# A change to a kernel

A Trainium2 kernel in raw Bass. Each change is traced through the code before it is run; then its result is given, and at the end why.

## The inputs

From the reference program:

~~~python
D_MODEL = 1024
BATCH = 1
SEQ = 256
DEPTH = 2
D_MIX = D_MODEL
DIFF_HEADS = 4
DIFF_QK_DIM = D_MIX // 16
DIFF_V_DIM = 2 * DIFF_QK_DIM
RET_HEADS = 4
RET_K_DIM = D_MIX // 16
RET_V_DIM = D_MIX // 8
D_FF = ((8 * D_MODEL // 3 + 255) // 256) * 256
Q_BLOCK = 128
RET_CHUNK = 128
NORM_EPS = 1e-6
HALF_STEP = 0.5
LAMBDA_INIT_STD = 0.1
DIFF_QK_W = DIFF_HEADS * 2 * DIFF_QK_DIM
DIFF_V_W = DIFF_HEADS * DIFF_V_DIM
RET_QK_W = RET_HEADS * RET_K_DIM
RET_V_W = RET_HEADS * RET_V_DIM
IN_COLS = 2 * DIFF_QK_W + DIFF_V_W + 2 * RET_QK_W + 2 * RET_V_W
OUT_ROWS = DIFF_V_W + RET_V_W
kernel_name = 'hymba_diffattn_retention_macaron'
_drawn_inputs = setup_inputs
def setup_inputs(seed: int = 0) -> dict:
    key = jax.random.key(seed)
    ks = jax.random.split(key, 20)
    f32 = jnp.float32
    def normal(k, shape, scale):
        return jax.random.normal(k, shape, f32) * scale
    def gain(k, shape):
        return 1.0 + 0.02 * jax.random.normal(k, shape, f32)
    return {
        'x': normal(ks[0], (BATCH, SEQ, D_MODEL), 1.0),
        'norm_ffn1': gain(ks[1], (DEPTH, D_MODEL)),
        'w1_gate': normal(ks[2], (DEPTH, D_MODEL, D_FF), D_MODEL ** -0.5),
        'w1_up': normal(ks[3], (DEPTH, D_MODEL, D_FF), D_MODEL ** -0.5),
        'w1_down': normal(ks[4], (DEPTH, D_FF, D_MODEL), D_FF ** -0.5),
        'norm_mix': gain(ks[5], (DEPTH, D_MODEL)),
        'w_in': normal(ks[6], (DEPTH, D_MODEL, IN_COLS), D_MODEL ** -0.5),
        'lambda_q1': normal(ks[7], (DEPTH, DIFF_QK_DIM), LAMBDA_INIT_STD),
        'lambda_k1': normal(ks[8], (DEPTH, DIFF_QK_DIM), LAMBDA_INIT_STD),
        'lambda_q2': normal(ks[9], (DEPTH, DIFF_QK_DIM), LAMBDA_INIT_STD),
        'lambda_k2': normal(ks[10], (DEPTH, DIFF_QK_DIM), LAMBDA_INIT_STD),
        'diff_subln': gain(ks[11], (DEPTH, DIFF_V_DIM)),
        'w_out': normal(ks[12], (DEPTH, OUT_ROWS, D_MODEL), OUT_ROWS ** -0.5),
        'norm_ffn2': gain(ks[13], (DEPTH, D_MODEL)),
        'w2_gate': normal(ks[14], (DEPTH, D_MODEL, D_FF), D_MODEL ** -0.5),
        'w2_up': normal(ks[15], (DEPTH, D_MODEL, D_FF), D_MODEL ** -0.5),
        'w2_down': normal(ks[16], (DEPTH, D_FF, D_MODEL), D_FF ** -0.5),
        'norm_final': gain(ks[17], (D_MODEL,)),
    }
def setup_inputs(seed=0):
    import zlib
    import numpy as np
    out = dict(_drawn_inputs(seed))
    spreads = {}
    factors = {'norm_ffn1': 3.58,
     'lambda_q2': 4.459,
     'diff_subln': 13.26,
     'norm_ffn2': 5.569,
     'norm_final': 8.251}
    for name, (base, spread) in spreads.items():
        noise = np.random.default_rng([zlib.crc32(name.encode()), seed]).standard_normal(out[name].shape)
        drawn = base * np.exp(spread * noise) if base else spread * noise
        out[name] = __import__('jax').numpy.asarray(drawn.astype(out[name].dtype))
    for name, factor in factors.items():
        out[name] = (out[name] * factor).astype(out[name].dtype)
    return out
~~~

## The kernel

This version passes the check below. Parts that the changes do not touch are left out, as marked.

~~~python
from contextlib import ExitStack
import numpy as np
import concourse.bass as bass
from concourse import mybir
F32 = mybir.dt.float32
F32R = mybir.dt.float32r
BF16 = mybir.dt.bfloat16
ALU = mybir.AluOpType
ACT = mybir.ActivationFunctionType
P = 128
D, SEQ, DEPTH = 1024, 256, 2
TT = SEQ // P
KT = D // P
F = ((8 * D // 3 + 255) // 256) * 256
CH = 256
STEPS = F // CH
HEADS = 4
QK = D // 16
V = 2 * QK
EPS = 1e-6
MASKED = -3.0e38
SCALE = QK ** -0.5
PIECE = 2048
RAW, SLOTS = 3, 6
AHEAD = 2
FFN_PIECES = 3 * STEPS
PROJ = 6
MIX_PIECES = 2 * (PROJ - 1) + 4 + 4
MIX0 = FFN_PIECES
FFN2 = MIX0 + MIX_PIECES
LP = FFN2 + FFN_PIECES
assert LP % SLOTS == 0 and STEPS % 2 == 1
LOOPED = (STEPS - 3) // 2
W0 = 2 * (PROJ - 1) + 4
SLOPES = [2.0 ** (-8.0 * (h + 1) / HEADS) for h in range(HEADS)]
LOG_DECAY = [float(np.log(1.0 - 2.0 ** (-5.0 - h))) for h in range(HEADS)]
LAM_INIT = [0.8 - 0.6 * float(np.exp(-0.3 * l)) for l in range(DEPTH)]
def build(nc, x_in, norm_ffn1, w1_gate, w1_up, w1_down, norm_mix, w_in, lam_q1, lam_k1, lam_q2, lam_k2,
          subln, w_out, norm_ffn2, w2_gate, w2_up, w2_down, norm_final, out):
    ctx = ExitStack()
    with ctx:
        def sb(name, shape, dt=F32):
            return ctx.enter_context(nc.sbuf_tensor(name, shape, dt))
        def sem(name):
            return ctx.enter_context(nc.semaphore(name))
# ... lines 46 to 52 left out
        aT_hi = sb("aT_hi", [P, 4, SEQ], F32R)
        aT_lo = sb("aT_lo", [P, 4, SEQ], F32R)
# ... lines 55 to 57 left out
        hidden = hid[:, 512:1024].rearrange("p (t n) -> p t n", t=TT)
# ... lines 59 to 62 left out
        qT = sb("qT", [P, HEADS, SEQ])
        kT = sb("kT", [P, HEADS, SEQ])
        rT = sb("rT", [P, 4, SEQ])
        bias8 = sb("bias8", [P, HEADS, SEQ])
        decay = sb("decay", [P, HEADS, SEQ])
        ident = sb("ident", [P, P])
        lams = qT[:, 0:2, :].rearrange("p a (b n) -> p (a b) n", b=2)
        gsub2 = sb("gsub2", [P, DEPTH, V])
        gsub = sb("gsub", [P, V])
        st = sb("st", [P, 64])
        ssq, rstd, tmp = st[:, 0:2], st[:, 2:4], st[:, 4:8]
        neg_half = st[:, 8:12]
        lam_dot, lam_exp, neg_init, neg_lam = st[:, 12:16], st[:, 16:20], st[:, 20:22], st[:, 22:23]
# ... lines 76 to 80 left out
        def z(h, c, a, b):
            o = ((h % 2) * 2 + c) * 384
            return wide[:, :, :].rearrange("p t n -> p (t n)")[:, o + a:o + b]
        def probsT(h, a, b):
            t = (qT, kT)[h % 2]
            return t[:, 2 * (h // 2):2 * (h // 2) + 2, :].rearrange("p a n -> p (a n)")[:, a:b]
        def retT(h, a, b):
            t = hid[:, :] if h < 2 else rqk[:, :, :].rearrange("p t n -> p (t n)")
            return t[:, (h % 2) * 384 + a:(h % 2) * 384 + b]
        acc = [ctx.enter_context(nc.psum_tensor(f"acc{i}", [P, 512], F32)) for i in range(4)]
        gu = [ctx.enter_context(nc.psum_tensor(f"gu{i}", [P, 512], F32)) for i in range(2)]
        tp = [ctx.enter_context(nc.psum_tensor(f"tp{i}", [P, 512], F32)) for i in range(2)]
# ... lines 93 to 99 left out
        slot_free = sem("slot_free")
        acc_ready, x_new, xg_ready, sq_done, rstd_done, xT_psum, xT_hi_done, xT_lo_done = (
            sem(n) for n in ("acc_ready", "x_new", "xg_ready", "sq_done", "rstd_done", "xT_psum", "xT_hi_done", "xT_lo_done"))
        rstd_tmp, normed = sem("rstd_tmp"), sem("normed")
        gu_ready, silu_done, hidden_done, hT_psum, hT_hi_done, hT_lo_done = (
            sem(n) for n in ("gu_ready", "silu_done", "hidden_done", "hT_psum", "hT_hi_done", "hT_lo_done"))
        proj_ready, proj_read = sem("proj_ready"), sem("proj_read")
        qkT_psum, qkT_done = sem("qkT_psum"), sem("qkT_done")
        scores_ready, max_done, negmax_done, exp_done, rec_steps, probs_part, probs_done = (
            sem(n) for n in ("scores_ready", "max_done", "negmax_done", "exp_done", "rec_steps", "probs_part", "probs_done"))
        probsT_psum, probsT_done, pv_ready, o_sq_done, o_rstd_done, o_done = (
            sem(n) for n in ("probsT_psum", "probsT_done", "pv_ready", "o_sq_done", "o_rstd_done", "o_done"))
        ret_ready, retT_done, ro_ready, ro_sq_done, ro_rstd_done, ro_done = (
# ... lines 113 to 117 left out
        PHASES = 3
        @block.sync
        def _(sp):
            sp.sem_inc(lo_done, RAW)
            sp.dma_start(x[:, 0, :], x_in[0, 0:P, :]).then_inc(x_loaded[0], 16)
            def load(layer, it, pos, srcs, n=PIECE):
                sp.wait_ge(lo_done, LP * layer + SLOTS * it + pos + 1)
                dst = raw[:, pos % RAW, 0:n]
                for half, src in enumerate(srcs):
                    if len(srcs[0].shape) == 3 and srcs[0].shape[1] == 4:
                        d = dst.rearrange("p (k g n) -> p k g n", k=4, g=2)[:, :, half, :]
                    else:
                        d = dst[:, half * n // 2:(half + 1) * n // 2]
                        if len(src.shape) == 3:
                            d = d.rearrange("p (k n) -> p k n", k=src.shape[1])
                    sp.dma_start(d, src).then_inc(raw_loaded[pos % RAW], 16)
            def ffn(layer, base, wg, wu, wd):
                def load_gu(it, pos, j):
                    for h in range(2):
                        rows = [w[layer, h * 512:(h + 1) * 512, bass.ds(j * CH, CH)].rearrange("(k p) n -> p k n", p=P)
                                for w in (wg, wu)]
                        load(layer, it, base + pos + h, rows)
                def load_down(it, pos, j):
                    load(layer, it, base + pos, [wd[layer, bass.ds(j * CH + k * P, P), :] for k in range(2)])
                load_gu(0, 0, 0)
                load_gu(0, 2, 1)
                load_down(0, 4, 0)
                with sp.Fori(0, LOOPED) as it:
                    for u in range(2):
                        load_gu(it, 5 + 3 * u, 2 * it + 2 + u)
                        load_down(it, 7 + 3 * u, 2 * it + 1 + u)
                e = FFN_PIECES - 4
                load_gu(0, e, STEPS - 1)
                load_down(0, e + 2, STEPS - 2)
                load_down(0, e + 3, STEPS - 1)
# ... lines 153 to 172 left out
        def _(pool):
            def load_gain(src):
                pool.dma_start(gain[:, :], src.partition_broadcast(P)).then_inc(gain_loaded, 16)
            def entry(q, tt):
                pool.wait_ge(sq_done, TT * q + tt + 1)
                nc.gpsimd.tensor_scalar(tmp[:, tt:tt + 1], ssq[:, tt:tt + 1], 1.0 / D, EPS, ALU.mult, ALU.add).then_inc(rstd_tmp, 1)
                pool.wait_ge(rstd_tmp, TT * q + tt + 1)
                nc.gpsimd.tensor_tensor(rstd[:, tt:tt + 1], tmp[:, tt:tt + 1], neg_half[:, 0:1], ALU.pow).then_inc(rstd_done, 1)
            def head_factor(layer, i, when, count, done):
                fs = slice(4 * i, 4 * i + 4)
                pool.wait_ge(when, count)
                nc.gpsimd.tensor_scalar(h_tmp[:, fs], h_ssq[:, fs], 1.0 / V, EPS, ALU.mult, ALU.add).then_inc(head_tmp, 1)
                pool.wait_ge(head_tmp, 4 * layer + i + 1)
                nc.gpsimd.tensor_tensor(h_rstd[:, fs], h_tmp[:, fs], neg_half, ALU.pow).then_inc(done, 1)
            nc.gpsimd.memset(ident[:, :], 0.0).then_inc(pool_steps, 1)
            nc.gpsimd.memset(neg_half, -0.5).then_inc(pool_steps, 1)
            pool.wait_ge(pool_steps, 2)
            nc.gpsimd.affine_select(out=ident[:, :], in_=ident[:, :], compare_op=ALU.not_equal, fill=1.0, base=0,
                                    pattern=[[-1, P]], channel_multiplier=1).then_inc(consts_made, 1)
            nc.gpsimd.iota(decay[:, :, :], pattern=[[0, HEADS], [1, SEQ]], base=0, channel_multiplier=-1,
                           allow_small_or_imprecise_dtypes=True).then_inc(pool_steps, 1)
            for i, lam in enumerate((lam_q1, lam_k1, lam_q2, lam_k2)):
                pool.dma_start(lams[:, i, :], lam.rearrange("l n -> (l n)").partition_broadcast(P)).then_inc(lam_loaded, 16)
            pool.dma_start(gsub2[:, :, :].rearrange("p l n -> p (l n)"),
                           subln.rearrange("l n -> (l n)").partition_broadcast(P)).then_inc(lam_loaded, 16)
            for l in range(DEPTH):
                nc.gpsimd.memset(neg_init[:, l:l + 1], -LAM_INIT[l]).then_inc(pool_steps, 1)
            for tt in range(TT):
                entry(0, tt)
            nc.gpsimd.iota(bias8[:, :, :], pattern=[[0, HEADS], [-1, SEQ]], base=P, channel_multiplier=1,
                           allow_small_or_imprecise_dtypes=True).then_inc(pool_steps, 1)
            pool.wait_ge(pool_steps, 4 + DEPTH)
            for h in range(HEADS):
                nc.gpsimd.tensor_scalar(bias8[:, h, :], bias8[:, h, :], -SLOPES[h] / SCALE, None, ALU.mult).then_inc(pool_steps, 1)
            pool.wait_ge(decay_exp, HEADS)
            nc.gpsimd.tensor_scalar(decay[:, :, :], decay[:, :, :], SCALE, None, ALU.mult).then_inc(pool_steps, 1)
            pool.wait_ge(pool_steps, 5 + HEADS + DEPTH)
            nc.gpsimd.affine_select(out=bias8[:, :, :], in_=bias8[:, :, :], compare_op=ALU.is_ge, fill=MASKED, base=P,
                                    pattern=[[0, HEADS], [-1, SEQ]], channel_multiplier=1).then_inc(consts_made, 1)
            nc.gpsimd.affine_select(out=decay[:, :, :], in_=decay[:, :, :], compare_op=ALU.is_ge, fill=0.0, base=0,
                                    pattern=[[0, HEADS], [1, SEQ]], channel_multiplier=-1).then_inc(consts_made, 1)
            def next_gain(q, src):
                pool.wait_ge(xg_ready, 4 * q + 4)
                load_gain(src)
            def mixer_and_ffn2_entry(layer):
                for tt in range(TT):
                    entry(3 * layer + 1, tt)
                next_gain(3 * layer + 1, norm_ffn2[layer, :])
                for pair in range(2):
                    head_factor(layer, pair, o_sq_done, 2 * layer + pair + 1, o_rstd_done)
                for tt in range(TT):
                    head_factor(layer, 2 + tt, ro_sq_done, 2 * layer + tt + 1, ro_rstd_done)
                for tt in range(TT):
                    entry(3 * layer + 2, tt)
            next_gain(0, norm_mix[0, :])
            mixer_and_ffn2_entry(0)
            if DEPTH > 1:
                with pool.Fori(1, DEPTH) as layer:
                    next_gain(3 * layer - 1, norm_ffn1[layer, :])
                    for tt in range(TT):
                        entry(3 * layer, tt)
                    next_gain(3 * layer, norm_mix[layer, :])
                    mixer_and_ffn2_entry(layer)
            next_gain(3 * DEPTH - 1, norm_final[:])
            for tt in range(TT):
                entry(3 * DEPTH, tt)
        @block.scalar
        def _(act):
            def split_hi(layer, pos, it=0, n=PIECE):
                act.wait_ge(raw_loaded[pos % RAW], 32 * (LP // RAW * layer + 2 * it + pos // RAW + 1))
                act.wait_ge(slot_free, LP * layer + SLOTS * it + pos + 1)
                nc.scalar.activation(w_hi[:, pos % SLOTS, 0:n], raw[:, pos % RAW, 0:n], ACT.Copy).then_inc(hi_done, 1)
            def ahead(layer, pos, some=range(AHEAD)):
                for p_ in some:
                    split_hi(layer, pos + p_)
            def ahead_after(layer, f, some):
                if f == 0:
                    ahead(layer, MIX0, some)
                else:
                    with act.If(layer < DEPTH - 1):
                        ahead(layer, LP, some)
            def squares(q, tt):
                if isinstance(q, int) and q == 0:
                    act.wait_ge(x_loaded[tt], 16)
                else:
                    act.wait_ge(x_new, 4 * (q - 1) + 2 * tt + 2)
                nc.scalar.activation(junk.bitcast(BF16)[:, tt * D:(tt + 1) * D], x[:, tt, :], ACT.Square, accum_out=ssq[:, tt:tt + 1]).then_inc(sq_done, 1)
            def xT_parts(q, tt):
                for half in range(2):
                    act.wait_ge(xT_psum, 4 * q + 2 * tt + half + 1)
                    nc.scalar.activation(xT_hi[:, 4 * half:4 * half + 4, tt * P:(tt + 1) * P],
                                         tp[half][:, :].rearrange("p (k n) -> p k n", k=4), ACT.Copy).then_inc(xT_hi_done, 1)
            def enter(q):
                for tt in range(TT):
                    xT_parts(q, tt)
                    squares(q, tt)
            def ffn(layer, f, base):
                s0 = STEPS * (2 * layer + f)
                def silu(s_, tt, it, pos):
                    if tt == 0:
                        act.wait_ge(gu_ready, s_ + 1)
                    else:
                        act.wait_ge(slot_free, SLOTS + LP * layer + SLOTS * it + base + pos + 1)
                    nc.scalar.activation(silu_g[:, tt, :], gu[tt][:, 0:CH], ACT.Silu, scale=rstd[:, tt:tt + 1]).then_inc(silu_done, 1)
                def hidden_hi(e, par, tt):
                    act.wait_ge(hT_psum, e + 1)
                    nc.scalar.activation(aT_hi[:, 2 * par:2 * par + 2, tt * P:(tt + 1) * P],
                                         tp[tt][:, 0:CH].rearrange("p (k n) -> p k n", k=2), ACT.Copy).then_inc(hT_hi_done, 1)
                def step(s_, par, it, pos, nxt):
                    silu(s_, 0, it, pos)
                    nxt(0)
                    silu(s_, 1, it, pos)
                    hidden_hi(2 * s_, par, 0)
                    nxt(1)
                    hidden_hi(2 * s_ + 1, par, 1)
                    nxt(2)
                def pieces(it, *lots):
                    return lambda i: None if lots[i] is None else split_hi(layer, base + lots[i], it)
                def last_lots(i):
                    if i == 0:
                        split_hi(layer, base + FFN_PIECES - 1)
                        ahead_after(layer, f, [0])
                    elif i == 1:
                        ahead_after(layer, f, [1])
                split_hi(layer, base + 2)
                act.wait_ge(rstd_done, TT * (3 * layer + 2 * f) + TT)
                step(s0, 0, 0, 1, pieces(0, 3, 4, None))
                step(s0 + 1, 1, 0, 3, pieces(0, 5, 6, 7))
                with act.Fori(0, LOOPED) as it:
                    for u in range(2):
                        p_ = 8 + 3 * u
                        step(s0 + 2 * it + 2 + u, u, it, 6 + 3 * u, pieces(it, p_, p_ + 1, p_ + 2))
                step(s0 + STEPS - 1, 0, 0, FFN_PIECES - 3, last_lots)
            def head_squares(n, src, done):
                dst, half = h_ssq[:, 4 * n:4 * n + 4], n % 2
                for i in range(4):
                    ins = nc.scalar.activation(junk[:, (4 * half + i) * P:(4 * half + i + 1) * P], src[:, i * P:(i + 1) * P], ACT.Square, accum_out=dst[:, i:i + 1])
                ins.then_inc(done, 1)
            def mixer(layer):
                def read_proj(c, tt, dst, func=ACT.Copy):
                    if tt == 0:
                        act.wait_ge(proj_ready, PROJ * layer + c + 1)
                    else:
                        act.wait_ge(slot_free, SLOTS + LP * layer + MIX0 + (2 * c + 2 if c < PROJ - 1 else W0))
                    nc.scalar.activation(dst, gu[tt][:, :], func, scale=rstd[:, tt:tt + 1]).then_inc(proj_read, 1)
                def exps(h):
                    act.wait_ge(negmax_done, HEADS * layer + h + 1)
                    for t, (a, b) in enumerate(((0, 256), (256, 384))):
                        for c in range(2):
                            i = (h % 2) * 4 + 2 * t + c
                            ins = nc.scalar.activation(z(h, c, a, b), z(h, c, a, b), ACT.Exp, bias=nmx[:, i:i + 1],
                                                       accum_out=sums[:, i:i + 1])
                    ins.then_inc(exp_done, 1)
                def read_probsT(h):
                    act.wait_ge(probsT_psum, HEADS * layer + h + 1)
                    nc.scalar.activation(probsT(h, 0, 384), tp[h % 2][:, 0:384], ACT.Copy).then_inc(probsT_done, 1)
                def mixed_hi(n, dst, src):
                    act.wait_ge(mT_psum, 4 * layer + n + 1)
                    nc.scalar.activation(dst, src[:, :].rearrange("p (k n) -> p k n", k=4), ACT.Copy).then_inc(mT_hi_done, 1)
                def prep(pos, n=PIECE):
                    split_hi(layer, MIX0 + pos, 0, n)
                act.wait_ge(rstd_done, TT * (3 * layer + 1) + TT)
                prep(2)
                for c, dst in enumerate((dq_dk[:, :, 0:512], dq_dk[:, :, 512:1024], dv[:, :, :])):
                    for tt in range(TT):
                        prep(2 * c + 3 + tt)
                        read_proj(c, tt, dst[:, tt, :])
                act.wait_ge(lam_steps, 2 * DEPTH)
                own = bass.ds(2 * layer, 2)
                nc.scalar.activation(lam_exp[:, own], lam_dot[:, own], ACT.Exp).then_inc(lam_exped, 1)
# ... lines 343 to 352 left out
                prep(13, PIECE // 2)
                act.wait_ge(pv_ready, 2 * layer + 1)
                head_squares(0, gu[1], o_sq_done)
                read_probsT(2)
                read_probsT(3)
                prep(14)
                read_proj(5, 0, gate[:, 0, :], ACT.Silu)
                act.wait_ge(pv_ready, 2 * layer + 2)
                head_squares(1, acc[0], o_sq_done)
                for tt in range(TT):
                    act.wait_ge(o_rstd_done, 2 * layer + tt + 1)
                    act.wait_ge(ro_ready, 2 * layer + tt + 1)
                    head_squares(2 + tt, tp[tt], ro_sq_done)
# ... lines 366 to 396 left out
        def _(dve):
            def split_lo(layer, pos, it=0, n=PIECE):
                dve.wait_ge(hi_done, LP * layer + SLOTS * it + pos + 1)
                nc.vector.tensor_tensor(w_lo[:, pos % SLOTS, 0:n], raw[:, pos % RAW, 0:n],
                                        w_hi[:, pos % SLOTS, 0:n].bitcast(F32), ALU.subtract).then_inc(lo_done, 1)
            def ahead(layer, pos, some=range(AHEAD)):
                for p_ in some:
                    split_lo(layer, pos + p_)
            def ahead_after(layer, f, some):
                if f == 0:
                    ahead(layer, MIX0, some)
                else:
                    with dve.If(layer < DEPTH - 1):
                        ahead(layer, LP, some)
            def lo_of(dst, src, hi, done):
                nc.vector.tensor_tensor(dst, src, hi.bitcast(F32), ALU.subtract).then_inc(done, 1)
            def residual(q, tt, factor, used):
                if factor is None:
                    dve.wait_ge(x_loaded[tt], 16)
                    dve.wait_ge(gain0_loaded, 16)
                else:
                    dve.wait_ge(gain_loaded, 16 * q)
                for half in range(2):
                    cols = slice(half * 512, (half + 1) * 512)
                    if factor is not None:
                        if (tt, half) != (1, 1):
                            dve.wait_ge(acc_ready, 3 * (q - 1) + 2 * tt + half + 1)
                        else:
                            dve.wait_ge(slot_free, SLOTS + used)
                        nc.vector.scalar_tensor_tensor(x[:, tt, cols], acc[2 * tt + half][:, :], factor, x[:, tt, cols],
                                                       ALU.mult, ALU.add).then_inc(x_new, 1)
                        dve.wait_ge(x_new, 4 * (q - 1) + 2 * tt + half + 1)
                    nc.vector.tensor_tensor(wide[:, tt, cols], x[:, tt, cols], gain[:, cols], ALU.mult).then_inc(xg_ready, 1)
            def xT_parts(q, tt):
                for half in range(2):
                    dve.wait_ge(xT_hi_done, 4 * q + 2 * tt + half + 1)
                    ks = slice(4 * half, 4 * half + 4)
                    lo_of(xT_lo[:, ks, tt * P:(tt + 1) * P], tp[half][:, :].rearrange("p (k n) -> p k n", k=4),
                          xT_hi[:, ks, tt * P:(tt + 1) * P], xT_lo_done)
            def enter(q, factor, used):
                for tt in range(TT):
                    residual(q, tt, factor, used)
                    xT_parts(q, tt)
            def ffn(layer, f, base):
                e0 = 2 * STEPS * (2 * layer + f)
                def hide(e, tt):
                    dve.wait_ge(silu_done, e + 1)
                    nc.vector.scalar_tensor_tensor(hidden[:, tt, :], gu[tt][:, CH:2 * CH], rstd[:, tt:tt + 1], silu_g[:, tt, :],
                                                   ALU.mult, ALU.mult).then_inc(hidden_done, 1)
                def hidden_lo(e, par, tt):
                    dve.wait_ge(hT_hi_done, e + 1)
                    ks = slice(2 * par, 2 * par + 2)
                    lo_of(aT_lo[:, ks, tt * P:(tt + 1) * P], tp[tt][:, 0:CH].rearrange("p (k n) -> p k n", k=2),
                          aT_hi[:, ks, tt * P:(tt + 1) * P], hT_lo_done)
                def step(e, par, it, nxt):
                    hide(e, 0)
                    nxt(0)
                    hide(e + 1, 1)
                    hidden_lo(e, par, 0)
                    nxt(1)
                    hidden_lo(e + 1, par, 1)
                    nxt(2)
                def pieces(it, *lots):
                    return lambda i: None if lots[i] is None else split_lo(layer, base + lots[i], it)
                def last_lots(i):
                    if i == 0:
                        split_lo(layer, base + FFN_PIECES - 1)
                        ahead_after(layer, f, [0])
                    elif i == 1:
                        ahead_after(layer, f, [1])
                split_lo(layer, base + 2)
                step(e0, 0, 0, pieces(0, 3, 4, None))
                step(e0 + 2, 1, 0, pieces(0, 5, 6, 7))
                with dve.Fori(0, LOOPED) as it:
                    for u in range(2):
                        p_ = 8 + 3 * u
                        step(e0 + 4 * it + 4 + 2 * u, u, it, pieces(it, p_, p_ + 1, p_ + 2))
                step(e0 + 2 * (STEPS - 1), 0, 0, last_lots)
            def mixer(layer):
                def prep(pos, n=PIECE):
                    split_lo(layer, MIX0 + pos, 0, n)
                def read_qkT(n, dst):
                    dve.wait_ge(qkT_psum, 6 * layer + n + 1)
                    nc.vector.tensor_copy(dst, tp[n % 2][:, :].rearrange("p (k n) -> p k n", k=4)).then_inc(qkT_done, 1)
                def biased_max(h):
# ... lines 482 to 492 left out
                    dve.wait_ge(max_done, 4 * (HEADS * layer + h + 1))
                    nc.vector.tensor_scalar(nmx[:, hs], mx[:, hs], -1.0, None, ALU.mult).then_inc(negmax_done, 1)
                def probs(h):
                    hs = slice((h % 2) * 4, (h % 2) * 4 + 4)
# ... lines 497 to 500 left out
                    odd = rec[:, (h % 2) * 4 + 1:(h % 2) * 4 + 4:2]
                    nc.vector.tensor_scalar(odd, odd, neg_lam, None, ALU.mult).then_inc(rec_steps, 1)
                    for t, (a, b) in enumerate(((0, 256), (256, 384))):
                        i = (h % 2) * 4 + 2 * t
                        nc.vector.tensor_scalar(z(h, 0, a, b), z(h, 0, a, b), rec[:, i:i + 1], None, ALU.mult).then_inc(probs_part, 1)
                    dve.wait_ge(rec_steps, 2 * g + 2)
                    for t, (a, b) in enumerate(((0, 256), (256, 384))):
                        i = (h % 2) * 4 + 2 * t + 1
                        dve.wait_ge(probs_part, 2 * g + t + 1)
                        nc.vector.scalar_tensor_tensor(z(h, 0, a, b), z(h, 1, a, b), rec[:, i:i + 1], z(h, 0, a, b),
                                                       ALU.mult, ALU.add).then_inc(probs_done, 1)
                def diff_norm(pair, src):
                    dve.wait_ge(o_rstd_done, 2 * layer + pair + 1)
                    for t in range(TT):
                        for hh in range(2):
                            i = 2 * t + hh
                            ins = nc.vector.scalar_tensor_tensor(
                                dv[:, t, (2 * pair + hh) * V:(2 * pair + hh + 1) * V], src[:, i * V:(i + 1) * V],
                                h_rstd[:, 4 * pair + i:4 * pair + i + 1], gsub[:, :], ALU.mult, ALU.mult)
                    ins.then_inc(o_done, 1)
                def mixed_lo(n, dst, hi, src):
                    dve.wait_ge(mT_hi_done, 4 * layer + n + 1)
                    lo_of(dst, src[:, :].rearrange("p (k n) -> p k n", k=4), hi, mT_lo_done)
# ... lines 524 to 600 left out
            for tt in range(TT):
                dve.wait_ge(rstd_done, TT * q + tt + 1)
                dve.wait_ge(xg_ready, 4 * q + 2 * tt + 2)
                for half in range(2):
                    cols = slice(half * 512, (half + 1) * 512)
                    nc.vector.tensor_scalar(x[:, tt, cols], wide[:, tt, cols], rstd[:, tt:tt + 1], None, ALU.mult).then_inc(normed, 1)
        @block.tensor
        def _(pe):
            def three(out_, s_hi, s_lo, m_hi, m_lo, first, last):
                nc.tensor.matmul(out_, s_hi, m_hi, start=first, stop=False)
                nc.tensor.matmul(out_, s_hi, m_lo, start=False, stop=False)
                return nc.tensor.matmul(out_, s_lo, m_hi, start=False, stop=last)
            def piece_ready(layer, pos, it=0):
                pe.wait_ge(lo_done, LP * layer + SLOTS * it + pos + 1 + RAW)
            def enter_T(q, tt):
                for half in range(2):
                    pe.wait_ge(xg_ready, 4 * q + 2 * tt + half + 1)
                    if tt:
                        pe.wait_ge(xT_lo_done, 4 * q + half + 1)
                    for k in range(4):
                        c = (4 * half + k) * P
                        ins = nc.tensor.transpose(tp[half][:, k * P:(k + 1) * P], wide[:, tt, c:c + P], ident[:, :])
                    ins.then_inc(xT_psum, 1)
            def project(layer, it, tt, pos, n_pieces, ready, hook=None, entry=None):
                kk = KT // n_pieces
                for h in range(n_pieces):
                    slot = (pos + h) % SLOTS
                    if tt == 0:
                        piece_ready(layer, pos + h, it)
                    for k in range(kk):
                        kt = h * kk + k
                        if entry is not None and kt in (0, KT // 2):
                            pe.wait_ge(xT_lo_done, 4 * entry + 2 * tt + (kt > 0) + 1)
                        if hook and kt == KT // 2:
                            hook()
                        cs, ts = slice(k * 512, (k + 1) * 512), slice(tt * P, (tt + 1) * P)
                        ins = three(gu[tt][:, :], xT_hi[:, kt, ts], xT_lo[:, kt, ts], w_hi[:, slot, cs], w_lo[:, slot, cs],
                                    kt == 0, kt == KT - 1)
                    if tt == 1:
                        ins.then_inc(slot_free, 1)
                if tt == 0:
                    ins.then_inc(ready, 1)
            def add_rows(layer, it, tt, pos, src_hi, src_lo, k0, first=False, last=False):
                if tt == 0:
                    piece_ready(layer, pos, it)
                slot = pos % SLOTS
                for half in range(2):
                    for k in range(2):
                        cs, ts = slice(k * D + half * 512, k * D + (half + 1) * 512), slice(tt * P, (tt + 1) * P)
                        ins = three(acc[2 * tt + half][:, :], src_hi[:, k0 + k, ts], src_lo[:, k0 + k, ts],
                                    w_hi[:, slot, cs], w_lo[:, slot, cs], first and k == 0, last and k == 1)
                    if (tt, half) == (1, 1):
                        ins.then_inc(slot_free, 1)
                    elif last:
                        ins.then_inc(acc_ready, 1)
            def ffn(layer, f, base):
                e0 = 2 * STEPS * (2 * layer + f)
                q = 3 * layer + 2 * f
                def up(e, it, pos, tt, hook=None, guard=True, entry=None):
                    if guard:
                        pe.wait_ge(hidden_done, e - 1)
                    project(layer, it, tt, base + pos, 2, gu_ready, hook, entry)
                def hidden_T(e, tt, guard=True):
                    pe.wait_ge(hidden_done, e + 1)
                    if guard:
                        pe.wait_ge(hT_lo_done, e - 1)
                    for k in range(2):
                        ins = nc.tensor.transpose(tp[tt][:, k * P:(k + 1) * P], hidden[:, tt, k * P:(k + 1) * P], ident[:, :])
                    ins.then_inc(hT_psum, 1)
                def down(e, it, pos, par, tt, **kw):
                    pe.wait_ge(hT_lo_done, e + 1)
                    add_rows(layer, it, tt, base + pos, aT_hi, aT_lo, 2 * par, **kw)
                up(e0, 0, 0, 0, lambda: enter_T(q, 1), guard=False, entry=q)
                up(e0 + 1, 0, 0, 1, guard=False, entry=q)
                hidden_T(e0, 0, guard=False)
                up(e0 + 2, 0, 2, 0, lambda: hidden_T(e0 + 1, 1, guard=False))
                up(e0 + 3, 0, 2, 1)
                for tt in range(TT):
                    hidden_T(e0 + 2 + tt, tt)
                    down(e0 + tt, 0, 4, 0, tt, first=True)
                with pe.Fori(0, LOOPED) as it:
                    for u in range(2):
                        e = e0 + 4 * it + 4 + 2 * u
                        for tt in range(TT):
                            up(e + tt, it, 5 + 3 * u, tt)
                        for tt in range(TT):
                            hidden_T(e + tt, tt)
                            down(e - 2 + tt, it, 7 + 3 * u, 1 - u, tt)
                e, p_ = e0 + 2 * (STEPS - 1), FFN_PIECES - 4
                for tt in range(TT):
                    up(e + tt, 0, p_, tt)
                for tt in range(TT):
                    if tt == 0:
                        hidden_T(e, 0)
                    down(e - 2 + tt, 0, p_ + 2, 1, tt)
                    if tt == 0:
                        hidden_T(e + 1, 1)
                    if tt:
                        enter_T(q + 1, 0)
                    down(e + tt, 0, p_ + 3, 0, tt, last=True)
            def mixer(layer):
                q = 3 * layer + 1
                n_read = 2 * PROJ * layer
                def block_of(c, tt, hook=None):
                    if c:
                        pe.wait_ge(proj_read, n_read + 2 * c - 1 + tt)
                    project(layer, 0, tt, MIX0 + 2 * c, 2 if c < PROJ - 1 else 4, proj_ready, hook, None if c else q)
                def transposes(dst, srcs, done):
                    for i, src in enumerate(srcs):
                        ins = nc.tensor.transpose(dst[:, i * P:(i + 1) * P], src, ident[:, :])
                    ins.then_inc(done, 1)
                def four(src):
                    return [src[:, i * P:(i + 1) * P] for i in range(4)]
                def scores(h):
                    for a, b, qt in ((0, SEQ, 1), (SEQ, 384, 0)):
                        for c in range(2):
                            rows = slice(c * QK, (c + 1) * QK)
                            ins = nc.tensor.matmul(acc[2 * (h % 2) + c][:, a:b], qT[rows, h, qt * P:(qt + 1) * P],
                                                   kT[rows, h, 0:b - a], start=True, stop=True)
                    ins.then_inc(scores_ready, 1)
                def transpose_probs(h):
                    pe.wait_ge(probs_done, 2 * (HEADS * layer + h) + 2)
                    transposes(tp[h % 2], [z(h, 0, i * P, (i + 1) * P) for i in range(3)], probsT_psum)
                def causal(dst, done):
                    for cols, pairs in dst:
                        for i, (blk, vt) in enumerate(pairs):
                            ins = nc.tensor.matmul(cols, blk, vt, start=i == 0, stop=i == len(pairs) - 1)
                    ins.then_inc(done, 1)
# ... lines 729 to 738 left out
                def qk_T(c, tt):
                    pe.wait_ge(proj_read, n_read + 2 * c - 1 + tt)
                    if c == 2:
                        pe.wait_ge(qkT_done, 6 * layer + tt + 1)
                    transposes(tp[tt], four(dq_dk[:, tt, (c - 1) * 512:c * 512]), qkT_psum)
# ... lines 744 to 788 left out
                def diff_T():
                    pe.wait_ge(o_done, 2 * layer + 2)
                    for tt in range(TT):
                        transposes(acc[2 + tt], four(dv[:, tt, :]), mT_psum)
# ... lines 793 to 812 left out
_INS = ['x', 'norm_ffn1', 'w1_gate', 'w1_up', 'w1_down', 'norm_mix', 'w_in', 'lambda_q1', 'lambda_k1', 'lambda_q2',
        'lambda_k2', 'diff_subln', 'w_out', 'norm_ffn2', 'w2_gate', 'w2_up', 'w2_down', 'norm_final']
def kernel(**inputs):
# ... lines 816 to 821 left out
    for name in _INS:
        a = _np.ascontiguousarray(inputs[name])
        arrays[f"in_{name}_dram"] = a
        args.append(nc.dram_tensor(f"in_{name}_dram", a.shape, _mybir.dt.from_np(a.dtype), kind="ExternalInput").ap())
    out = nc.dram_tensor("out_0_dram", (1, 256, 1024), _mybir.dt.float32, kind="ExternalOutput").ap()
# ... lines 827 to 830 left out
~~~

## The check

Each version is built for the chip and then run in the instruction-level simulator with its race detector on. The run must end, and the outputs must be finite and agree with the reference within bounds. A version can fail by a data race, a semaphore race, a deadlock, NaN or inf, wrong values, a read of memory that it has not written, or a refusal by the build. The simulator fills memory that was never written with NaN and refuses most reads of bytes that still belong to an earlier tile. The race detector takes semaphore waits and drains, with what follows from them, as order. Queue order serves between TensorE's matmuls and transposes, except in the row-tile case below; on another engine it does not order a compute instruction's write after an earlier compute instruction's read, whatever the distance. It also counts as data races, when nothing orders them, two engines on one PSUM bank and 32-partition quadrant, reads included; two matmuls from different row tiles of one tiling mode into one bank and quadrant; and two Pool instructions in which different Q7 cores both read or both write the same 16 partitions, the cores being counted from each operand's start partition. A wait on an engine's compute instruction covers its earlier compute instructions. Most reads of SBUF or PSUM bytes last written under another tensor's name are refused, padding included.

## Change 1, to the kernel above

~~~diff
--- before.py
+++ after.py
@@ -5,6 +5,7 @@
 F32 = mybir.dt.float32
 F32R = mybir.dt.float32r
 BF16 = mybir.dt.bfloat16
+U16 = mybir.dt.uint16
 ALU = mybir.AluOpType
 ACT = mybir.ActivationFunctionType
 P = 128
@@ -66,6 +67,9 @@
         bias8 = sb("bias8", [P, HEADS, SEQ])
         decay = sb("decay", [P, HEADS, SEQ])
         ident = sb("ident", [P, P])
+        halves = kT[:, 0:2, :].rearrange("p a n -> p (a n)").bitcast(U16).rearrange("p (t h n) -> p t h n", t=TT, h=2)
+        halvesT = kT[:, 2:4, :].rearrange("p a n -> p (a n)").bitcast(U16).rearrange("p (t h n) -> p t h n", t=TT, h=2)
+        hidT = qT[:, 2:4, :]
         lams = qT[:, 0:2, :].rearrange("p a (b n) -> p (a b) n", b=2)
         gsub2 = sb("gsub2", [P, DEPTH, V])
         gsub = sb("gsub", [P, V])
@@ -103,6 +107,9 @@
         rstd_tmp, normed = sem("rstd_tmp"), sem("normed")
         gu_ready, silu_done, hidden_done, hT_psum, hT_hi_done, hT_lo_done = (
             sem(n) for n in ("gu_ready", "silu_done", "hidden_done", "hT_psum", "hT_hi_done", "hT_lo_done"))
+        pool_seen, halves_seen = sem("pool_seen"), sem("halves_seen")
+        halves_done, halvesT_loaded, hidT_done, dT_hi_done, dT_lo_done = (
+            sem(n) for n in ("halves_done", "halvesT_loaded", "hidT_done", "dT_hi_done", "dT_lo_done"))
         proj_ready, proj_read = sem("proj_ready"), sem("proj_read")
         qkT_psum, qkT_done = sem("qkT_psum"), sem("qkT_done")
         scores_ready, max_done, negmax_done, exp_done, rec_steps, probs_part, probs_done = (
@@ -184,6 +191,32 @@
                 nc.gpsimd.tensor_scalar(h_tmp[:, fs], h_ssq[:, fs], 1.0 / V, EPS, ALU.mult, ALU.add).then_inc(head_tmp, 1)
                 pool.wait_ge(head_tmp, 4 * layer + i + 1)
                 nc.gpsimd.tensor_tensor(h_rstd[:, fs], h_tmp[:, fs], neg_half, ALU.pow).then_inc(done, 1)
+            def next_gain(q, src):
+                pool.wait_ge(xg_ready, 4 * q + 4)
+                load_gain(src)
+            def turn_out(d, e, tt):
+                pool.wait_ge(hidden_done, e + 1)
+                pool.sem_inc(pool_seen, 1)
+                nc.gpsimd.tensor_copy(halves[:, tt, :, :], hidden[:, tt, :].bitcast(U16).rearrange("p (n h) -> p h n", h=2)).then_inc(halves_done, 1)
+            def turn_back(d, tt):
+                pool.wait_ge(halvesT_loaded, 16 * d + 16)
+                pool.sem_inc(pool_seen, 1)
+                nc.gpsimd.tensor_copy(hidT[:, tt, :].bitcast(U16).rearrange("p (n h) -> p h n", h=2), halvesT[:, tt, :, :]).then_inc(hidT_done, 1)
+            def step(d, e, again=True):
+                for tt in range(TT):
+                    turn_out(d + tt, e + tt, tt)
+                for tt in range(TT):
+                    if again:
+                        pool.wait_ge(dT_lo_done, d + tt - 1)
+                    turn_back(d + tt, tt)
+            def first_steps(layer, f):
+                i = 2 * layer + f
+                step(2 * (STEPS - 1) * i, 2 * STEPS * i, False)
+            def ffn(layer, f):
+                i = 2 * layer + f
+                d0, e0 = 2 * (STEPS - 1) * i, 2 * STEPS * i
+                with pool.Fori(1, STEPS - 1) as s_:
+                    step(2 * s_ + d0, 2 * s_ + e0)
             nc.gpsimd.memset(ident[:, :], 0.0).then_inc(pool_steps, 1)
             nc.gpsimd.memset(neg_half, -0.5).then_inc(pool_steps, 1)
             pool.wait_ge(pool_steps, 2)
@@ -199,6 +232,8 @@
                 nc.gpsimd.memset(neg_init[:, l:l + 1], -LAM_INIT[l]).then_inc(pool_steps, 1)
             for tt in range(TT):
                 entry(0, tt)
+            next_gain(0, norm_mix[0, :])
+            first_steps(0, 0)
             nc.gpsimd.iota(bias8[:, :, :], pattern=[[0, HEADS], [-1, SEQ]], base=P, channel_multiplier=1,
                            allow_small_or_imprecise_dtypes=True).then_inc(pool_steps, 1)
             pool.wait_ge(pool_steps, 4 + DEPTH)
@@ -211,9 +246,6 @@
                                     pattern=[[0, HEADS], [-1, SEQ]], channel_multiplier=1).then_inc(consts_made, 1)
             nc.gpsimd.affine_select(out=decay[:, :, :], in_=decay[:, :, :], compare_op=ALU.is_ge, fill=0.0, base=0,
                                     pattern=[[0, HEADS], [1, SEQ]], channel_multiplier=-1).then_inc(consts_made, 1)
-            def next_gain(q, src):
-                pool.wait_ge(xg_ready, 4 * q + 4)
-                load_gain(src)
             def mixer_and_ffn2_entry(layer):
                 for tt in range(TT):
                     entry(3 * layer + 1, tt)
@@ -224,16 +256,17 @@
                     head_factor(layer, 2 + tt, ro_sq_done, 2 * layer + tt + 1, ro_rstd_done)
                 for tt in range(TT):
                     entry(3 * layer + 2, tt)
-            next_gain(0, norm_mix[0, :])
-            mixer_and_ffn2_entry(0)
-            if DEPTH > 1:
-                with pool.Fori(1, DEPTH) as layer:
-                    next_gain(3 * layer - 1, norm_ffn1[layer, :])
+            for layer in range(DEPTH):
+                if layer:
                     for tt in range(TT):
                         entry(3 * layer, tt)
                     next_gain(3 * layer, norm_mix[layer, :])
-                    mixer_and_ffn2_entry(layer)
-            next_gain(3 * DEPTH - 1, norm_final[:])
+                    first_steps(layer, 0)
+                ffn(layer, 0)
+                mixer_and_ffn2_entry(layer)
+                next_gain(3 * layer + 2, norm_ffn1[layer + 1, :] if layer < DEPTH - 1 else norm_final[:])
+                first_steps(layer, 1)
+                ffn(layer, 1)
             for tt in range(TT):
                 entry(3 * DEPTH, tt)
         @block.scalar
@@ -267,25 +300,44 @@
                     xT_parts(q, tt)
                     squares(q, tt)
             def ffn(layer, f, base):
-                s0 = STEPS * (2 * layer + f)
+                i = 2 * layer + f
+                s0, d0 = STEPS * i, 2 * (STEPS - 1) * i
                 def silu(s_, tt, it, pos):
                     if tt == 0:
                         act.wait_ge(gu_ready, s_ + 1)
                     else:
                         act.wait_ge(slot_free, SLOTS + LP * layer + SLOTS * it + base + pos + 1)
                     nc.scalar.activation(silu_g[:, tt, :], gu[tt][:, 0:CH], ACT.Silu, scale=rstd[:, tt:tt + 1]).then_inc(silu_done, 1)
-                def hidden_hi(e, par, tt):
-                    act.wait_ge(hT_psum, e + 1)
+                def turn(d, tt):
+                    act.wait_ge(halves_done, d + 1)
+                    act.sem_inc(halves_seen, 1)
+                    act.dma_start(halvesT[:, tt, :, :].rearrange("p h (k n) -> p (h k) n", k=2),
+                                  halves[:, tt, :, :].rearrange("p h n -> p (h n)"), transpose=True).then_inc(halvesT_loaded, 16)
+                def turned_hi(d, par, tt):
+                    act.wait_ge(hidT_done, d + 1)
+                    nc.scalar.activation(aT_hi[:, 2 * par:2 * par + 2, tt * P:(tt + 1) * P],
+                                         hidT[:, tt, :].rearrange("p (k n) -> p k n", k=2), ACT.Copy).then_inc(dT_hi_done, 1)
+                def last_hi(par, tt):
+                    act.wait_ge(hT_psum, 2 * i + tt + 1)
                     nc.scalar.activation(aT_hi[:, 2 * par:2 * par + 2, tt * P:(tt + 1) * P],
                                          tp[tt][:, 0:CH].rearrange("p (k n) -> p k n", k=2), ACT.Copy).then_inc(hT_hi_done, 1)
-                def step(s_, par, it, pos, nxt):
+                def step(s_, d, par, it, pos, nxt):
+                    silu(s_, 0, it, pos)
+                    nxt(0)
+                    turn(d, 0)
+                    silu(s_, 1, it, pos)
+                    nxt(1)
+                    turn(d + 1, 1)
+                    turned_hi(d, par, 0)
+                    nxt(2)
+                    turned_hi(d + 1, par, 1)
+                def last_step(s_, par, it, pos, nxt):
                     silu(s_, 0, it, pos)
                     nxt(0)
                     silu(s_, 1, it, pos)
-                    hidden_hi(2 * s_, par, 0)
+                    last_hi(par, 0)
                     nxt(1)
-                    hidden_hi(2 * s_ + 1, par, 1)
-                    nxt(2)
+                    last_hi(par, 1)
                 def pieces(it, *lots):
                     return lambda i: None if lots[i] is None else split_hi(layer, base + lots[i], it)
                 def last_lots(i):
@@ -296,13 +348,13 @@
                         ahead_after(layer, f, [1])
                 split_hi(layer, base + 2)
                 act.wait_ge(rstd_done, TT * (3 * layer + 2 * f) + TT)
-                step(s0, 0, 0, 1, pieces(0, 3, 4, None))
-                step(s0 + 1, 1, 0, 3, pieces(0, 5, 6, 7))
+                step(s0, d0, 0, 0, 1, pieces(0, 3, 4, None))
+                step(s0 + 1, d0 + 2, 1, 0, 3, pieces(0, 5, 6, 7))
                 with act.Fori(0, LOOPED) as it:
                     for u in range(2):
                         p_ = 8 + 3 * u
-                        step(s0 + 2 * it + 2 + u, u, it, 6 + 3 * u, pieces(it, p_, p_ + 1, p_ + 2))
-                step(s0 + STEPS - 1, 0, 0, FFN_PIECES - 3, last_lots)
+                        step(s0 + 2 * it + 2 + u, d0 + 4 * it + 4 + 2 * u, u, it, 6 + 3 * u, pieces(it, p_, p_ + 1, p_ + 2))
+                last_step(s0 + STEPS - 1, 0, 0, FFN_PIECES - 3, last_lots)
             def head_squares(n, src, done):
                 dst, half = h_ssq[:, 4 * n:4 * n + 4], n % 2
                 for i in range(4):
@@ -438,24 +490,39 @@
                     residual(q, tt, factor, used)
                     xT_parts(q, tt)
             def ffn(layer, f, base):
-                e0 = 2 * STEPS * (2 * layer + f)
-                def hide(e, tt):
+                i = 2 * layer + f
+                e0, d0 = 2 * STEPS * i, 2 * (STEPS - 1) * i
+                def hide(e, tt, guard=None):
                     dve.wait_ge(silu_done, e + 1)
+                    if guard is not None:
+                        dve.wait_ge(halves_done, guard)
                     nc.vector.scalar_tensor_tensor(hidden[:, tt, :], gu[tt][:, CH:2 * CH], rstd[:, tt:tt + 1], silu_g[:, tt, :],
                                                    ALU.mult, ALU.mult).then_inc(hidden_done, 1)
-                def hidden_lo(e, par, tt):
-                    dve.wait_ge(hT_hi_done, e + 1)
+                def turned_lo(d, par, tt):
+                    dve.wait_ge(dT_hi_done, d + 1)
+                    ks = slice(2 * par, 2 * par + 2)
+                    lo_of(aT_lo[:, ks, tt * P:(tt + 1) * P], hidT[:, tt, :].rearrange("p (k n) -> p k n", k=2),
+                          aT_hi[:, ks, tt * P:(tt + 1) * P], dT_lo_done)
+                def last_lo(par, tt):
+                    dve.wait_ge(hT_hi_done, 2 * i + tt + 1)
                     ks = slice(2 * par, 2 * par + 2)
                     lo_of(aT_lo[:, ks, tt * P:(tt + 1) * P], tp[tt][:, 0:CH].rearrange("p (k n) -> p k n", k=2),
                           aT_hi[:, ks, tt * P:(tt + 1) * P], hT_lo_done)
-                def step(e, par, it, nxt):
-                    hide(e, 0)
+                def step(e, d, par, it, nxt, guard=True):
+                    hide(e, 0, d - 1 if guard else None)
                     nxt(0)
-                    hide(e + 1, 1)
-                    hidden_lo(e, par, 0)
+                    hide(e + 1, 1, d if guard else None)
                     nxt(1)
-                    hidden_lo(e + 1, par, 1)
+                    turned_lo(d, par, 0)
                     nxt(2)
+                    turned_lo(d + 1, par, 1)
+                def last_step(e, d, par, nxt):
+                    hide(e, 0, d - 1)
+                    nxt(0)
+                    hide(e + 1, 1, d)
+                    last_lo(par, 0)
+                    nxt(1)
+                    last_lo(par, 1)
                 def pieces(it, *lots):
                     return lambda i: None if lots[i] is None else split_lo(layer, base + lots[i], it)
                 def last_lots(i):
@@ -465,13 +532,13 @@
                     elif i == 1:
                         ahead_after(layer, f, [1])
                 split_lo(layer, base + 2)
-                step(e0, 0, 0, pieces(0, 3, 4, None))
-                step(e0 + 2, 1, 0, pieces(0, 5, 6, 7))
+                step(e0, d0, 0, 0, pieces(0, 3, 4, None), False)
+                step(e0 + 2, d0 + 2, 1, 0, pieces(0, 5, 6, 7))
                 with dve.Fori(0, LOOPED) as it:
                     for u in range(2):
                         p_ = 8 + 3 * u
-                        step(e0 + 4 * it + 4 + 2 * u, u, it, pieces(it, p_, p_ + 1, p_ + 2))
-                step(e0 + 2 * (STEPS - 1), 0, 0, last_lots)
+                        step(e0 + 4 * it + 4 + 2 * u, d0 + 4 * it + 4 + 2 * u, u, it, pieces(it, p_, p_ + 1, p_ + 2))
+                last_step(e0 + 2 * (STEPS - 1), d0 + 2 * (STEPS - 1), 0, last_lots)
             def mixer(layer):
                 def prep(pos, n=PIECE):
                     split_lo(layer, MIX0 + pos, 0, n)
@@ -654,50 +721,46 @@
                     elif last:
                         ins.then_inc(acc_ready, 1)
             def ffn(layer, f, base):
-                e0 = 2 * STEPS * (2 * layer + f)
+                i = 2 * layer + f
+                e0, d0 = 2 * STEPS * i, 2 * (STEPS - 1) * i
                 q = 3 * layer + 2 * f
                 def up(e, it, pos, tt, hook=None, guard=True, entry=None):
                     if guard:
                         pe.wait_ge(hidden_done, e - 1)
                     project(layer, it, tt, base + pos, 2, gu_ready, hook, entry)
-                def hidden_T(e, tt, guard=True):
+                def hidden_T(e, tt):
                     pe.wait_ge(hidden_done, e + 1)
-                    if guard:
-                        pe.wait_ge(hT_lo_done, e - 1)
                     for k in range(2):
                         ins = nc.tensor.transpose(tp[tt][:, k * P:(k + 1) * P], hidden[:, tt, k * P:(k + 1) * P], ident[:, :])
                     ins.then_inc(hT_psum, 1)
-                def down(e, it, pos, par, tt, **kw):
-                    pe.wait_ge(hT_lo_done, e + 1)
+                def down(ready, it, pos, par, tt, **kw):
+                    pe.wait_ge(*ready)
                     add_rows(layer, it, tt, base + pos, aT_hi, aT_lo, 2 * par, **kw)
                 up(e0, 0, 0, 0, lambda: enter_T(q, 1), guard=False, entry=q)
                 up(e0 + 1, 0, 0, 1, guard=False, entry=q)
-                hidden_T(e0, 0, guard=False)
-                up(e0 + 2, 0, 2, 0, lambda: hidden_T(e0 + 1, 1, guard=False))
+                up(e0 + 2, 0, 2, 0)
                 up(e0 + 3, 0, 2, 1)
                 for tt in range(TT):
-                    hidden_T(e0 + 2 + tt, tt)
-                    down(e0 + tt, 0, 4, 0, tt, first=True)
+                    down((dT_lo_done, d0 + tt + 1), 0, 4, 0, tt, first=True)
                 with pe.Fori(0, LOOPED) as it:
                     for u in range(2):
-                        e = e0 + 4 * it + 4 + 2 * u
+                        n = 4 * it + 4 + 2 * u
                         for tt in range(TT):
-                            up(e + tt, it, 5 + 3 * u, tt)
+                            up(e0 + n + tt, it, 5 + 3 * u, tt)
                         for tt in range(TT):
-                            hidden_T(e + tt, tt)
-                            down(e - 2 + tt, it, 7 + 3 * u, 1 - u, tt)
+                            down((dT_lo_done, d0 + n - 1 + tt), it, 7 + 3 * u, 1 - u, tt)
                 e, p_ = e0 + 2 * (STEPS - 1), FFN_PIECES - 4
                 for tt in range(TT):
                     up(e + tt, 0, p_, tt)
                 for tt in range(TT):
                     if tt == 0:
                         hidden_T(e, 0)
-                    down(e - 2 + tt, 0, p_ + 2, 1, tt)
+                    down((dT_lo_done, d0 + 2 * (STEPS - 1) - 1 + tt), 0, p_ + 2, 1, tt)
                     if tt == 0:
                         hidden_T(e + 1, 1)
                     if tt:
                         enter_T(q + 1, 0)
-                    down(e + tt, 0, p_ + 3, 0, tt, last=True)
+                    down((hT_lo_done, 2 * i + tt + 1), 0, p_ + 3, 0, tt, last=True)
             def mixer(layer):
                 q = 3 * layer + 1
                 n_read = 2 * PROJ * layer
~~~

### Trace

1. The diff, hunk by hunk.
 - `U16` is added.
 - `halves` = `kT[:, 0:2, :]`, `halvesT` = `kT[:, 2:4, :]`, `hidT` = `qT[:, 2:4, :]`, as views.
 - Semaphores added: `pool_seen`, `halves_seen`, `halves_done`, `halvesT_loaded`, `hidT_done`, `dT_hi_done`, `dT_lo_done`.
 - Pool gains `turn_out`, `turn_back`, `step`, `first_steps`, `ffn`. `next_gain(0, ...)` and `first_steps(0, 0)` move ahead of the bias8 iota. The layer loop becomes Python.
 - Scalar: `turn` (transposing DMA), `turned_hi`, `last_hi`; `nxt` calls move.
 - Vector: `hide` gains a guard; `turned_lo` and `last_lo` replace `hidden_lo`.
 - Tensor: `hidden_T` remains for the last step only; `down` waits on a passed pair.

2. Sizes and indices. F = 2816, so STEPS = 11, LOOPED = 4 and FFN_PIECES = 33. Ten steps per FFN go through the DMA: `d0` = 20i, `e0` = 22i. Pool runs `first_steps` plus `Fori(1, 10)`, ten in all, matching ACT and DVE (2 + 4*2). The last step counts `hT_*` by 2i+tt+1, two per FFN. The counts agree.

3. Does the turned data have the right layout? `halves[i, tt, h, c]` holds half h of `hidden[i, tt, c]`: 2*2*256 u16 = 2048 bytes, which is `kT[:, 0:2, :]`. The DMA input is [128, 512] and the output [128, 4, 128]. Block j = 2h+k gives `halvesT[p, tt, h, k*128+i] = halves[i, tt, h, k*128+p]`. `turn_back` interleaves the halves, so `hidT[p, tt, k*128+i] = hidden[i, tt, k*128+p]`, just what the removed transposes left in `tp[tt]`. A uint16 value is below 2^24, so the Pool copy would be exact even through fp32.

4. Are the operands legal? Pool touches SBUF only. The transpose is issued from ACT, has 2-byte elements, 128 partitions and an SBUF destination, as the Trainium skill's DMA page requires. All transposes are on ACT's stream, so two streams never overlap. Its table names bf16 and fp16 for the 2-byte dtypes; nothing printed shows uint16 refused. `lams` uses `qT[:, 0:2, :]`, disjoint from `hidT`. Each view is written before it is read, under its own tensor's name.

5. Reuse of `hidden`. `hide(e, 0, d - 1)` for step 1 (d = 2) waits `halves_done` ≥ 1, so `turn_out(0)` has read tt 0; `hide(e+1, 1, d)` waits 2. The last step uses d = d0+20, hence 19 and 20. The unguarded first step of a later FFN follows the guarded last step of the previous one, and its `silu_done` follows new matmuls. `dve.wait_ge(halves_done, guard)` closes this.

6. Reuse of `hidT` and `aT_*`. `turn_back(d+tt)` waits `dT_lo_done` ≥ d+tt-1: for d = 2, values 1 and 2, the previous readers. For `aT_hi` of step 2 (par 0), the earlier reader is `down` of step 0. PE issues that before `up` of step 2, whose `gu_ready` precedes the silu, hide, turn and `turned_hi` of step 2. The removed `hT_psum` wait is thus replaced by `act.wait_ge(gu_ready, s_ + 1)`. The same holds in the middle (step 6 against down of 4), and `last_hi` waits `hT_psum` after the loop's downs.

7. Reuse of `tp`. In the last step `hidden_T` overwrites banks whose last readers were the xT parts; `up(e0 + 1, ..., entry=q)` already made PE wait on `xT_lo_done`. `enter_T(q + 1, 0)` waits `xg_ready`, which DVE issues after `last_lo`. No unordered bank access appears.

8. Can it stop? Step 0: DVE hides tt 0; Pool copies; ACT issues turn 0, silu 1, piece 4, turn 1; DVE hides tt 1 after piece 3; Pool's second copy follows; then the turn-backs. In the first loop step the third lot is piece 10, which needs `slot_free` 11: five freed pieces, 0 to 4. Piece 4 is freed by `down` on `dT_lo_done` d0+2, from step 0. At u = 1, piece 13 needs piece 7 freed, by `down` on d0+4, from step 1. The final `last_lots` are the old pieces. Pool's bias8 setup now comes after the first step, yet the printed ACT and DVE lines of that step do not wait for it. ACT's prelude is left out; no cycle shows in the print.

9. Next, the new DMA semaphore. ACT does
 `act.wait_ge(halves_done, d + 1)`, then the DMA `.then_inc(halvesT_loaded, 16)`, once as `turn(d, 0)` and once as `turn(d + 1, 1)`.
 Pool does `pool.wait_ge(halvesT_loaded, 16 * d + 16)` for tt 0 and 16*d+32 for tt 1. Can the first wait be met by the second DMA's increments?

10. By hand, d = 0. `turn(0, 0)` is issued once `halves_done` = 1. `turn(1, 1)` waits for `halves_done` ≥ 2 alone, after a silu and a split. Pool performs `turn_out(0)`, `turn_out(1)`, then waits 16. Nothing makes ACT wait for the first DMA before the second: `hidT_done` is first waited in `turned_hi(d, par, 0)`, after both issues. So DMA 0 and DMA 1 may both be in flight, and the value 16 can be made from either's increments.

11. Does one queue order them? The Trainium skill's DMA page says completion is not FIFO per issuing engine, and that two in-flight DMAs sharing a semaphore can satisfy the earlier one's wait with the later one's engine completions. Being on ACT's queue therefore does not help. `pool.sem_inc(pool_seen, 1)` and `act.sem_inc(halves_seen, 1)` are never waited on in the printed code and add no edge between the DMAs.

12. Do the other trips repair it? At d = 2 both older DMAs are complete, since Pool waited 32 before `turn_out(2)`, so the base is clean. But waits 48 and 64 again face two outstanding transfers; d = 18 likewise (304 and 320). Every step has an ambiguous first wait. The second is sound, needing both. By contrast, x uses `x_loaded[tt]`, and both DMAs on a `raw_loaded` slot are awaited together at 32.

13. Consequence. `turn_back(d, 0)` reads `halvesT[:, 0]` on a wait that DMA d+1 could have satisfied. That is first a semaphore race; the read of DMA d's bytes would also be unordered as a data access, but that follows from the same ambiguous wait.

14. Other places. Gain loads: `next_gain(3*layer+2, ...)` still waits `xg_ready` 4q+4, and six loads answer the final 16*6. Omitted lines, partly in `load`, `mixer`, `biased_max`, `probs`, `diff_out` and `kernel`, do not bear on this finding.

15. Weighing. Layout, reuse and progress hold in the printed code. The certain defect, present from the first FFN step, is the shared `halvesT_loaded` with two transposes outstanding and a wait for the first alone. The forecast is a semaphore race; a pass would need the detector to treat DMAs of one queue as ordered, which the Trainium skill denies.

Verdict before the run: it fails with a semaphore race (chance of passing: 17 in 100).

### Result

The version failed with a semaphore race.

~~~text
SemaphoreRace: Pool (I-671) waits for semaphore $136 halvesT_loaded >= 16, which can be met by Activation (I-1051) (incremented it to 16) and also by Activation (I-1065) (incremented it to 32): on hardware the wait may pass after either.
~~~

## Trying a fix

Steps 9 to 13 found it: Pool's wait for `halvesT_loaded` >= 16 is `turn_back(0, 0)`, and Activation's I-1051 and I-1065 are `turn(0, 0)` and `turn(1, 1)`. A possible repair is one semaphore per `tt`, counted 16 per step, keeping both transposes in flight.

~~~diff
--- before.py
+++ after.py
@@ -109,6 +109,7 @@
             sem(n) for n in ("gu_ready", "silu_done", "hidden_done", "hT_psum", "hT_hi_done", "hT_lo_done"))
         pool_seen, halves_seen = sem("pool_seen"), sem("halves_seen")
-        halves_done, halvesT_loaded, hidT_done, dT_hi_done, dT_lo_done = (
-            sem(n) for n in ("halves_done", "halvesT_loaded", "hidT_done", "dT_hi_done", "dT_lo_done"))
+        halves_done, hidT_done, dT_hi_done, dT_lo_done = (
+            sem(n) for n in ("halves_done", "hidT_done", "dT_hi_done", "dT_lo_done"))
+        halvesT_loaded = [sem(f"halvesT_loaded{t}") for t in range(TT)]
         proj_ready, proj_read = sem("proj_ready"), sem("proj_read")
         qkT_psum, qkT_done = sem("qkT_psum"), sem("qkT_done")
@@ -200,5 +201,5 @@
                 nc.gpsimd.tensor_copy(halves[:, tt, :, :], hidden[:, tt, :].bitcast(U16).rearrange("p (n h) -> p h n", h=2)).then_inc(halves_done, 1)
             def turn_back(d, tt):
-                pool.wait_ge(halvesT_loaded, 16 * d + 16)
+                pool.wait_ge(halvesT_loaded[tt], 8 * (d - tt) + 16)
                 pool.sem_inc(pool_seen, 1)
                 nc.gpsimd.tensor_copy(hidT[:, tt, :].bitcast(U16).rearrange("p (n h) -> p h n", h=2), halvesT[:, tt, :, :]).then_inc(hidT_done, 1)
@@ -313,5 +314,5 @@
                     act.sem_inc(halves_seen, 1)
                     act.dma_start(halvesT[:, tt, :, :].rearrange("p h (k n) -> p (h k) n", k=2),
-                                  halves[:, tt, :, :].rearrange("p h n -> p (h n)"), transpose=True).then_inc(halvesT_loaded, 16)
+                                  halves[:, tt, :, :].rearrange("p h n -> p (h n)"), transpose=True).then_inc(halvesT_loaded[tt], 16)
                 def turned_hi(d, par, tt):
                     act.wait_ge(hidT_done, d + 1)
~~~

Each semaphore now has one DMA outstanding: the next `turn` for the same `tt` waits on a later `turn_out`, which Pool issues after this step's waits. `8 * (d - tt) + 16` gives 16 at d = 0 and 176 at d = 20, ten steps later. One more semaphore is used. What remains is a fault hidden behind the first, in left-out lines or in the uint16 transpose; the printed reuse and counts hold, so a pass is likelier. Chance of passing: 82 in 100.

The patched version passed the check.

The pass confirms the cause: with `halvesT_loaded` split by `tt`, the wait has a single DMA that can meet it; the patched version was not run on a chip. The patch cures the fault. ACT still issues the second transpose without waiting for the first to complete, so no overlap and no part of the change is given up, at the price of one more semaphore. No other printed DMA semaphore shows the same slip.

## Why change 1 failed

The deciding rule is in the message and in the page that step 11 cites, which says that two in-flight DMAs sharing a semaphore can meet the earlier one's wait, and reports stale data seen on trn2. By that page a chip could let Pool read `halvesT[:, 0]` early (not run).

Before the change these lines had no DMA: PE transposed `hidden` into `tp`, and ACT waited on `hT_psum`.

The trace in hindsight. The forecast was right, by the true cause. Steps 9 to 11 decided it, and they hold.

Recounted and right: 48 and 64 at d = 2, 304 and 320 at d = 18, six gain loads, pieces 10 and 13. Step 14 has a false detail: `load` is printed whole, and no `diff_out` appears in the printed code; the finding does not rest on it.

Step 4 left open whether a uint16 transpose is accepted, and step 8 leaned on ACT's left-out prelude. The patched version keeps both and passes, so the build and the simulator accept them. The same pass bears out the layout and the buffer reuse of steps 3 and 5 to 7, in the simulator.

To carry over. When a change puts two DMAs in flight, from one queue or from two, check whether any wait needs only the first of them; if both increment the same semaphore, that wait is ambiguous, since not even a shared queue orders their completions.
